# A change to a kernel

A Trainium2 kernel in Tile for eight cores. Each change is traced through the code before it is run; then its result is given, and at the end why.

## The inputs

From the reference program:

~~~python
D_MODEL = 1024
BATCH = 1
SEQ = 1024
DEPTH = 2
CHUNK = 64
HEAD_DIM = 64
N_HEADS = D_MODEL // HEAD_DIM
A_BLOCK = 128
A_GROUP_CH = 128
A_WIDTH = D_MODEL
A_GROUPS = A_WIDTH // A_GROUP_CH
B_HEADS = N_HEADS
IDX_HEADS = 8
IDX_DIM = 64
TOPK_MAX = 256
Q_BLOCK = 128
C_HEADS = N_HEADS
C_KV_HEADS = N_HEADS // 8
WINDOW = 128
WINDOW_CHUNKS = WINDOW // CHUNK
N_BUCKETS = 32
MAX_DISTANCE = 128
D_FF = 4 * D_MODEL
EPS = 1e-6
N_EVEN = (DEPTH + 1) // 2
N_ODD = DEPTH // 2
EVEN_IN_WIDTHS = (A_WIDTH, A_WIDTH, B_HEADS * HEAD_DIM, HEAD_DIM, HEAD_DIM,
                  IDX_HEADS * IDX_DIM, IDX_DIM, IDX_HEADS)
EVEN_OUT_WIDTH = A_WIDTH + B_HEADS * HEAD_DIM
ODD_IN_WIDTH = C_HEADS * HEAD_DIM + 2 * C_KV_HEADS * HEAD_DIM
kernel_name = "hybrid_streaming_gmlp_dsa_swa_block"
_drawn_inputs = setup_float32
def setup_float32(seed: int = 0) -> dict:
    key = jax.random.key(0)
    ks = jax.random.split(key, 16)
    f32 = jnp.float32
    nrm = lambda k, shape, scale: jax.random.normal(k, shape, f32) * scale
    return {
        "x": nrm(ks[0], (BATCH, SEQ, D_MODEL), 1.0),
        "rel_bias": nrm(ks[1], (N_BUCKETS, N_HEADS), 0.5),
        "norm_g": 1.0 + nrm(ks[2], (DEPTH, 4, D_MODEL), 0.05),
        "ffn_w1": nrm(ks[3], (DEPTH, D_MODEL, D_FF), D_MODEL ** -0.5),
        "ffn_w2": nrm(ks[4], (DEPTH, D_FF, D_MODEL), D_FF ** -0.5),
        "ab_w_in": nrm(ks[5], (N_EVEN, D_MODEL, sum(EVEN_IN_WIDTHS)), D_MODEL ** -0.5),
        "ab_w_out": nrm(ks[6], (N_EVEN, EVEN_OUT_WIDTH, D_MODEL), EVEN_OUT_WIDTH ** -0.5),
        "a_w_s": nrm(ks[7], (N_EVEN, A_GROUPS, A_BLOCK, A_BLOCK), A_BLOCK ** -0.5),
        "a_b_s": 1.0 + nrm(ks[8], (N_EVEN, A_GROUPS, A_BLOCK), 0.01),
        "a_ln_g": 1.0 + nrm(ks[9], (N_EVEN, A_WIDTH), 0.05),
        "a_ln_b": nrm(ks[10], (N_EVEN, A_WIDTH), 0.02),
        "c_w_in": nrm(ks[11], (N_ODD, D_MODEL, ODD_IN_WIDTH), D_MODEL ** -0.5),
        "c_w_out": nrm(ks[12], (N_ODD, C_HEADS * HEAD_DIM, D_MODEL), (C_HEADS * HEAD_DIM) ** -0.5),
        "c_sinks": nrm(ks[13], (N_ODD, C_HEADS), 1.0),
    }
def setup_float32(seed=0):
    import zlib
    import numpy as np
    out = dict(_drawn_inputs(seed))
    spreads = {}
    factors = {}
    for name, (base, spread) in spreads.items():
        noise = np.random.default_rng([zlib.crc32(name.encode()), seed]).standard_normal(out[name].shape)
        drawn = base * np.exp(spread * noise) if base else spread * noise
        out[name] = __import__('jax').numpy.asarray(drawn.astype(out[name].dtype))
    for name, factor in factors.items():
        out[name] = (out[name] * factor).astype(out[name].dtype)
    return out
def setup_inputs():
    return {k: jnp.asarray(v).astype(jnp.bfloat16) for k, v in setup_float32(0).items()}
~~~

## The kernel

This version passes the check below.

~~~python
import math
from contextlib import ExitStack
import ml_dtypes
import numpy as np
import concourse.bass as bass
from concourse import mybir
BF = mybir.dt.bfloat16
F32 = mybir.dt.float32
ACT = mybir.ActivationFunctionType
ALU = mybir.AluOpType
AX = mybir.AxisListType
NEG = -30000.0
NEG2 = -65536.0
BIG = -1.0e30
EPS = 1e-6
NIT = 10
DEPTH_DMA = 3
GATE = 13
RG = [list(range(8))]
def input_shard_spec():
    return {"x": (None, ("core_a", "core_b", "hbm"), None)}
def _bucket_onehot():
    rel = np.arange(-255, 128)
    n = np.abs(rel)
    nf = np.maximum(n, 1).astype(np.float32)
    large = 8 + (np.log(nf / np.float32(8)) / np.float32(math.log(16.0)) * np.float32(8)).astype(np.int32)
    large = np.minimum(large, 15)
    b = np.where(rel > 0, 16, 0) + np.where(n < 8, n, large)
    oh = np.zeros((32, 384), np.float32)
    oh[b, np.arange(383)] = 1.0
    oh[15, :383] -= 1.0
    return oh.astype(ml_dtypes.bfloat16)
def kernel(tc, ins, outs):
    nc = tc.nc
    out = outs[0]
    bf = lambda a: np.ascontiguousarray(a).astype(ml_dtypes.bfloat16)
    SYNC = mybir.DependencyInfo(mybir.DependencyClass.Sync, mybir.DependencyReason.DATA)
    c_id = nc.inline_tensor(bf(np.concatenate([np.eye(128), np.eye(128)[::-1]], axis=1)), name="c_id")
    c_oh = nc.inline_tensor(_bucket_onehot(), name="c_oh")
    pm = np.zeros((1, 1792), np.float32)
    pm[:, :896] = BIG
    c_pm = nc.inline_tensor(bf(pm), name="c_pm")
    hm = np.zeros((1, 8 * 64), np.float32)
    hm[:, :64] = NEG
    c_hm = nc.inline_tensor(bf(hm), name="c_hm")
    sel10 = np.zeros((8, 8, 128), np.float32)
    for g in range(8):
        sel10[g, g] = 1.0
    c_sel = nc.inline_tensor(bf(sel10.reshape(8, 1024)), name="c_sel")
    pw = 3.0 ** -np.arange(1, NIT + 2)
    pw = np.concatenate([pw, np.stack([-2 * pw, -pw], axis=1).reshape(-1)]).astype(np.float32)[None]
    c_pw = nc.inline_tensor(pw, name="c_pw")
    vec_d = nc.dram_tensor("vec_d", [16, 384], BF)
    x = ins["x"]
    kpn = lambda w: w.rearrange("(k p) n -> p k n", p=128)
    w3 = kpn(ins["ab_w_in"][0])
    wo3 = kpn(ins["ab_w_out"][0])
    c3 = kpn(ins["c_w_in"][0])
    co3 = kpn(ins["c_w_out"][0])
    ng = ins["norm_g"]
    ET = mybir.EngineType
    es = ExitStack()
    early = ExitStack()
    attn = ExitStack()
    with es, tc.manual_schedule(engines={ET.PE, ET.Activation, ET.DVE, ET.Pool, ET.SP}):
        pool = lambda name, bufs=1, st=es, **k: st.enter_context(tc.sbuf_pool(name=name, bufs=bufs, **k))
        cp = pool("const")
        ap = pool("act")
        wr = pool("wring", 6)
        psA = es.enter_context(tc.psum_pool(name="psA", bufs=2))
        psB = es.enter_context(tc.psum_pool(name="psB", bufs=2))
        psC = es.enter_context(tc.psum_pool(name="psC", bufs=2))
        ep = pool("early", 1, early)
        rings = [wr] * 6
        state = {"n": 0}
        wdmas = []
        def big():
            return psA.tile([128, 1024], F32, name="big")
        def bank(dt=F32):
            return psB.tile([128, 512 if dt == F32 else 1024], dt, name="bank" + ("f" if dt == F32 else "b"), tag="bank")
        def small():
            return psC.tile([128, 512], F32, name="small")
        def wdma(o, i):
            d = nc.sync.dma_start(out=o, in_=i)
            if len(wdmas) >= DEPTH_DMA:
                tc.add_manual_dep(d.ins, wdmas[-DEPTH_DMA].ins.name, SYNC, reason="weight load pacing")
            if state.get("after"):
                state["after"][1] -= 1
                tc.add_manual_dep(d.ins, state["after"][0].ins.name, SYNC, reason="exchange first")
                if not state["after"][1]:
                    state["after"] = None
            wdmas.append(d)
        def load_w(src):
            t = rings[state["n"] % len(rings)].tile([128, 8, 1024], BF, name="w")
            state["n"] += 1
            for k in range(0, 8, 2):
                wdma(t[:, k:k + 2, :], src[:, k:k + 2, :])
            return t
        xt = ap.tile([128, 1024], BF, name="xt")
        nc.sync.dma_start(out=xt[:], in_=x[0])
        mhalf = cp.tile([128, 1], F32, name="mhalf")
        nc.vector.memset(mhalf[:], -0.5)
        junkV = cp.tile([128, 1024], BF, name="junkV")
        nc.vector.memset(junkV[:, 0:256], 0.5)
        warm = cp.tile([128, 1], F32, name="warm")
        nc.scalar.activation(warm[:], mhalf[:], ACT.Gelu)
        ngr = ep.tile([64, 128], BF, name="ngr")
        nc.scalar.dma_start(out=ngr[:], in_=ng.rearrange("l i (k p) -> (l i k) p", p=128))
        idf = cp.tile([128, 256], BF, name="idf")
        nc.sync.dma_start(out=idf[:], in_=c_id[:, :])
        ident, flip = idf[:, 0:128], idf[:, 128:256]
        widx = ep.tile([128, 8, 712], BF, name="widx", tag="widx")
        wdma(widx[:, :, 0:128], w3[:, :, 3072:3200])
        wdma(widx[:, :, 640:712], w3[:, :, 3712:3784])
        wdma(widx[:, :, 128:640], w3[:, :, 3200:3712])
        onesf = cp.tile([128, 128], F32, name="onesf")
        nc.vector.memset(onesf[:], 1.0)
        mine = ep.tile([128, 322], BF, name="mine")
        nc.vector.memset(mine[:, 320:322], 1.0)
        adm = ep.tile([128, 1024], BF, name="adm")
        nc.vector.memset(adm[:, 896:1024], 0.0)
        nc.vector.memset(adm[0:64, 960:1024], BIG)
        NPW = 3 * (NIT + 1)
        pwt = ep.tile([128, NPW], F32, name="pwt")
        nc.gpsimd.dma_start(out=pwt[:], in_=c_pw[0:1, :].to_broadcast([128, NPW]))
        oh = ep.tile([32, 384], BF, name="oh")
        nc.gpsimd.dma_start(out=oh[:], in_=c_oh[:, :])
        rb = ep.tile([32, 16], BF, name="rb")
        nc.gpsimd.dma_start(out=rb[:], in_=ins["rel_bias"][:, :])
        skb = cp.tile([128, 2, 16], BF, name="skb")
        G = ep.tile([128, 15, 322], BF, name="G")
        junkA = cp.tile([128, 1024], BF, name="junkA")
        def col(name, bufs=2, n=1):
            return cp.tile([128, n], F32, name=name, bufs=bufs)
        def rpow(v):
            r = col("rpow", 3)
            nc.gpsimd.tensor_tensor(out=r[:], in0=v, in1=mhalf[:], op=ALU.pow)
            return r
        def meansq(src, name):
            s = col(name)
            n = src.shape[1]
            nc.scalar.activation(junkA[:, 0:n], src, ACT.Square, scale=1.0 / 32.0, accum_out=s[:])
            return s
        def row_scale(r, p):
            dg = ap.tile([128, 128], F32, name="dg")
            nc.vector.tensor_scalar(out=dg[:], in0=ident, scalar1=r[:], scalar2=None, op0=ALU.mult)
            nc.tensor.matmul(p[:, 0:128], lhsT=onesf[:], rhs=dg[:], start=True, stop=True)
            return p
        def keep_warm(n):
            p = bank()
            for _ in range(n):
                nc.tensor.matmul(p[:, 0:256], lhsT=junkV[:, 0:128], rhs=junkV[:, 0:256], start=True, stop=True)
        keep_warm(12)
        ms = meansq(xt[:], "msx")
        vv = col("vv")
        nc.vector.tensor_scalar(out=vv[:], in0=ms[:], scalar1=EPS, scalar2=None, op0=ALU.add)
        gpb = bank(BF)
        nc.tensor.transpose(gpb[:, 0:64], ngr[:], ident[0:64, 0:64])
        gT = cp.tile([128, 64], F32, name="gT")
        nc.vector.tensor_copy(gT[:], gpb[:, 0:64])
        gcol = lambda l, i: gT[:, (l * 4 + i) * 8:(l * 4 + i) * 8 + 8]
        def transpose_half(src, n):
            t = bank(BF)
            for k in range(4):
                nc.tensor.transpose(t[:, k * 128:(k + 1) * 128], src[:, n * 512 + k * 128:n * 512 + (k + 1) * 128], ident)
            return t
        def evac_half(t, dst, n, g, ks=4):
            t3 = t[:, 0:512].rearrange("p (k q) -> p k q", k=4)
            if ks:
                nc.vector.tensor_tensor(out=dst[:, n * 4:n * 4 + ks, :], in0=t3[:, 0:ks, :], in1=g[:, n * 4:n * 4 + ks].unsqueeze(2).to_broadcast([128, ks, 128]), op=ALU.mult)
            for k in range(ks, 4):
                nc.scalar.activation(dst[:, n * 4 + k, :], t3[:, k, :], ACT.Copy, scale=g[:, n * 4 + k:n * 4 + k + 1])
        xT = ap.tile([128, 8, 128], BF, name="xT", bufs=2)
        tt = [transpose_half(xt[:], n) for n in range(2)]
        evac_half(tt[0], xT, 0, gcol(0, 0))
        evac_half(tt[1], xT, 1, gcol(0, 0), 2)
        r0 = rpow(vv[:])
        nc.gpsimd.memset(G[:, 0:7, :], 0.0)
        pk = small()
        for which, c0 in ((0, 0), (1, 640)):
            for half in range(2):
                for k in range(8):
                    nc.tensor.matmul(pk[half * 64:half * 64 + 64, which * 128:which * 128 + 128], lhsT=widx[:, k, c0:c0 + 64], rhs=xT[:, k, :], start=k == 0, stop=k == 7)
        for k in range(8):
            nc.tensor.matmul(pk[:, 256:320], lhsT=xT[:, k, :], rhs=widx[:, k, 64:128], start=k == 0, stop=k == 7)
        rps = row_scale(r0, small())
        rB = ep.tile([128, 128], F32, name="rB0")
        nc.vector.tensor_copy(rB[:], rps[:, 0:128])
        nc.vector.tensor_tensor(out=mine[:, 0:256].rearrange("p (a c) -> p a c", a=2), in0=pk[:, 0:256].rearrange("p (a c) -> p a c", a=2), in1=rB[:].unsqueeze(1).to_broadcast([128, 2, 128]), op=ALU.mult)
        mlast = nc.vector.tensor_scalar(out=mine[:, 256:320], in0=pk[:, 256:320], scalar1=r0[:], scalar2=None, op0=ALU.mult)
        state["after"] = [mlast, DEPTH_DMA]
        with tc.collective(replica_groups=RG, shared_outs=[G[:, 7:15, :]], sems=1) as cc:
            (recv,) = cc.sems
            inc = cc.remote_dma_broadcast_einops(G[:, 7:15, :], mine[:], remote_sem=recv, repeat="R p f -> S p R f")
            cc.wait_inc(recv, inc, acquire=[G[:, 7:15, :]])
        iqT = ep.tile([128, 4, 128], BF, name="iqT")
        ps = small()
        for k in range(8):
            nc.tensor.matmul(ps[:, 0:8], lhsT=xT[:, k, :], rhs=widx[:, k, 704:712], start=k == 0, stop=k == 7)
        iw = ep.tile([128, 8], F32, name="iw")
        nc.vector.tensor_copy(iw[:], ps[:, 0:8])
        diag = ep.tile([128, 8, 128], BF, name="diag")
        for hh in range(8):
            nc.vector.tensor_scalar(out=diag[:, hh, :], in0=ident, scalar1=iw[:, hh:hh + 1], scalar2=None, op0=ALU.mult)
        ps = small()
        for m in range(4):
            for k in range(8):
                nc.tensor.matmul(ps[:, m * 128:(m + 1) * 128], lhsT=widx[:, k, 128 + m * 128:256 + m * 128], rhs=xT[:, k, :], start=k == 0, stop=k == 7)
        keep_warm(12)
        nc.scalar.copy(iqT[:], ps[:].rearrange("p (m q) -> p m q", m=4))
        pid = nc.sync.partition_id()
        nc.sync.dma_start(out=adm[:, 0:896], in_=c_pm[0:1, bass.ds(pid * 128, 896)].to_broadcast([128, 896]))
        hmt = cp.tile([128, 64], BF, name="hmt")
        nc.sync.dma_start(out=hmt[:], in_=c_hm[0:1, bass.ds(pid * 64, 64)].to_broadcast([128, 64]))
        wq_v = load_w(w3[:, :, 1024:2048])
        D = {}
        D["gm"] = gm = ep.tile([128, 5, 1024], BF, name="gm", tag="widx")
        D["ug"], D["vh"], D["sv"] = gm[:, 2, :], gm[:, 3, :], gm[:, 4, :]
        nc.sync.dma_start(out=gm[:, 0, :], in_=ins["a_ln_g"][0:1, :].to_broadcast([128, 1024]))
        nc.sync.dma_start(out=gm[:, 1, :], in_=ins["a_ln_b"][0:1, :].to_broadcast([128, 1024]))
        wq_u = load_w(w3[:, :, 0:1024])
        wq_q = load_w(w3[:, :, 2048:3072])
        pidv = nc.vector.partition_id()
        ikT = ep.tile([128, 8, 128], BF, name="ikT")
        nc.vector.tensor_copy(ikT[:], G[:, bass.ds(pidv, 8), 128:256])
        xnT = ap.tile([128, 8, 128], BF, name="xT", bufs=2)
        nc.gpsimd.tensor_tensor(out=xnT[:], in0=xT[:], in1=rB[:].unsqueeze(1).to_broadcast([128, 8, 128]), op=ALU.mult)
        selt = ep.tile([8, 8, 128], BF, name="selt")
        nc.gpsimd.dma_start(out=selt[:], in_=c_sel.rearrange("a (b c) -> a b c", b=8))
        wsr = ep.tile([128, 8, 128], BF, name="wsr")
        nc.gpsimd.dma_start(out=wsr[:], in_=ins["a_w_s"][0].rearrange("g t s -> t g s"))
        bsr = ep.tile([8, 128], BF, name="bsr")
        nc.gpsimd.dma_start(out=bsr[:], in_=ins["a_b_s"][0])
        nc.gpsimd.dma_start(out=skb[:, 0, :], in_=ins["c_sinks"][0].unsqueeze(0).to_broadcast([128, 16]))
        nc.gpsimd.dma_start(out=skb[:, 1, :], in_=ins["rel_bias"][15].unsqueeze(0).to_broadcast([128, 16]))
        pidg = nc.gpsimd.partition_id()
        kT = ap.tile([128, 2, 8, 128], BF, name="kT")
        nc.gpsimd.memset(kT[64:128, 0], 0.0)
        nc.gpsimd.memset(kT[0:64, 1], 0.0)
        for half in range(2):
            nc.gpsimd.tensor_copy(kT[half * 64:half * 64 + 64, half], G[half * 64:half * 64 + 64, bass.ds(pidg, 8), 0:128])
        Vx = ap.tile([128, 8, 65], BF, name="Vx")
        nc.gpsimd.tensor_copy(Vx[:], G[:, bass.ds(pidg, 8), 256:321])
        scp = [psA.tile([128, 512], F32, name="scp", tag="big") for _ in range(2)]
        rlt = {}
        def iqk(hp):
            rls = [ep.tile([128, 1024], BF, name="rl", bufs=4) for _ in range(2)]
            for n in range(2):
                bs = [bank(), bank()] if n == 0 else [small(), small()]
                for e in range(2):
                    nc.tensor.matmul(bs[e][:], lhsT=iqT[e * 64:e * 64 + 64, hp, :], rhs=ikT[e * 64:e * 64 + 64, n * 4:n * 4 + 4, :], start=True, stop=True)
                nc.scalar.activation(rls[0][:, n * 512:(n + 1) * 512], bs[0][:], ACT.Relu)
                nc.vector.tensor_scalar(out=rls[1][:, n * 512:(n + 1) * 512], in0=bs[1][:], scalar1=0.0, scalar2=None, op0=ALU.max)
            rlt[hp] = rls
        def iacc(hp):
            for n in range(2):
                for e in range(2):
                    hh = hp * 2 + e
                    nc.tensor.matmul(scp[n][:], lhsT=diag[:, hh, :], rhs=rlt[hp][e][:, n * 512:(n + 1) * 512], start=hh == 0, stop=hh == 7)
        iqk(0)
        for hp in range(4):
            if hp < 3:
                iqk(hp + 1)
            iacc(hp)
        mn2 = ep.tile([128, 2], F32, name="mn2")
        mx2 = ep.tile([128, 2], F32, name="mx2")
        mn, mx = (ep.tile([128, 1], F32, name=n_) for n_ in ("mn", "mx"))
        sc = ep.tile([128, 1024], F32, name="sc")
        for n in range(2):
            sl = slice(n * 512, (n + 1) * 512)
            nc.vector.tensor_reduce(out=mn2[:, n:n + 1], in_=scp[n][:], axis=AX.X, op=ALU.min)
            nc.vector.tensor_tensor_reduce(out=sc[:, sl], in0=scp[n][:], in1=adm[:, sl], scale=1.0, scalar=-3.0e38, op0=ALU.add, op1=ALU.max, accum_out=mx2[:, n:n + 1])
        nc.vector.tensor_tensor(out=mn[:], in0=mn2[:, 0:1], in1=mn2[:, 1:2], op=ALU.min)
        nc.vector.tensor_tensor(out=mx[:], in0=mx2[:, 0:1], in1=mx2[:, 1:2], op=ALU.max)
        wd = ep.tile([128, 1], F32, name="wd")
        nc.vector.tensor_tensor(out=wd[:], in0=mx[:], in1=mn[:], op=ALU.subtract)
        ab = ep.tile([128, 1], F32, name="ab")
        nc.vector.scalar_tensor_tensor(out=ab[:], in0=mn[:], scalar=-1.0, in1=mx[:], op0=ALU.mult, op1=ALU.max)
        nc.vector.tensor_scalar(out=ab[:], in0=ab[:], scalar1=1e-5, scalar2=1e-20, op0=ALU.mult, op1=ALU.add)
        nc.vector.scalar_tensor_tensor(out=wd[:], in0=wd[:], scalar=1.001, in1=ab[:], op0=ALU.mult, op1=ALU.add)
        sp = ep.tile([128, NPW], F32, name="sp")
        nc.vector.tensor_scalar(out=sp[:], in0=pwt[:, 0:NPW], scalar1=wd[:], scalar2=None, op0=ALU.mult)
        spn = lambda it: sp[:, NIT + 1 + 2 * it:NIT + 3 + 2 * it]
        nc.vector.tensor_tensor(out=wd[:], in0=mn[:], in1=wd[:], op=ALU.add)
        tt_ = col("tt_", 2, 2)
        nc.vector.tensor_scalar(out=tt_[:], in0=spn(0), scalar1=wd[:], scalar2=None, op0=ALU.add)
        lo, hi = ep.tile([128, 1], F32, name="lo"), ep.tile([128, 1], F32, name="hi")
        def proj(wt):
            p = big()
            for n in range(2):
                for k in range(8):
                    nc.tensor.matmul(p[:, n * 512:(n + 1) * 512], lhsT=xnT[:, k, :], rhs=wt[:, k, n * 512:(n + 1) * 512], start=k == 0, stop=k == 7)
            return p
        def f_bias():
            vps = small()
            nc.tensor.matmul(vps[0:16, 0:384], lhsT=rb[:], rhs=oh[:], start=True, stop=True)
            vec = ep.tile([16, 384], BF, name="vec")
            nc.scalar.copy(vec[:], vps[0:16, 0:384])
            nc.gpsimd.dma_start(out=vec_d[:, :], in_=vec[:])
        def f_bias2():
            D["Bt"] = Bt = cp.tile([128, 16, 256], BF, name="Bt")
            src = bass.AP(tensor=vec_d[:, :].tensor, offset=0, ap=[[1, 128], [384, 16], [1, 256]])
            nc.gpsimd.dma_start(out=Bt[:], in_=src)
        def f_v():
            vp = proj(wq_v)
            D["vg"] = vg = ep.tile([128, 1024], F32, name="vg", tag="f4")
            nc.scalar.activation(vg[:], vp[:], ACT.Gelu)
        def f_v2():
            vg = D["vg"]
            st = ep.tile([128, 2, 6], F32, name="st")
            for n in range(2):
                nc.vector.bn_stats(st[:, n, :], vg[:, n * 512:(n + 1) * 512])
            mv = ep.tile([128, 2], F32, name="mv")
            nc.vector.bn_aggr(mv[:], st[:])
            ve = col("ve")
            nc.vector.tensor_scalar(out=ve[:], in0=mv[:, 1:2], scalar1=EPS, scalar2=None, op0=ALU.add)
            rv = rpow(ve[:])
            nb = col("nb")
            nc.gpsimd.tensor_tensor(out=nb[:], in0=mv[:, 0:1], in1=rv[:], op=ALU.mult)
            nc.gpsimd.tensor_scalar(out=D["vh"], in0=vg[:], scalar1=rv[:], scalar2=nb[:], op0=ALU.mult, op1=ALU.subtract)
        def f_u():
            up = proj(wq_u)
            nc.scalar.activation(D["ug"], up[:], ACT.Gelu)
        def f_ln():
            nc.gpsimd.tensor_tensor(out=D["vh"], in0=D["vh"], in1=D["gm"][:, 0, :], op=ALU.mult)
            nc.gpsimd.tensor_tensor(out=D["vh"], in0=D["vh"], in1=D["gm"][:, 1, :], op=ALU.add)
        def f_ws():
            D["wsT"] = wsT = ep.tile([128, 8, 128], BF, name="wsT")
            tp = bank(BF)
            for g in range(8):
                nc.tensor.transpose(tp[:, g * 128:(g + 1) * 128], wsr[:, g, :], ident)
            nc.scalar.copy(wsT[:], tp[:].rearrange("p (g t) -> p g t", g=8))
            nc.gpsimd.memset(wsT[64:128, :, 0:64], 0.0)
        def f_q():
            D["qT"] = qT = ap.tile([128, 8, 128], BF, name="qT", tag="qT")
            for m2 in range(2):
                ps = small()
                for m in range(4):
                    c0 = (m2 * 4 + m) * 128
                    for k in range(8):
                        nc.tensor.matmul(ps[:, m * 128:(m + 1) * 128], lhsT=wq_q[:, k, c0:c0 + 128], rhs=xnT[:, k, :], start=k == 0, stop=k == 7)
                nc.scalar.activation(qT[:, m2 * 4:m2 * 4 + 4, :], ps[:].rearrange("p (m q) -> p m q", m=4), ACT.Copy, scale=0.125)
        def f_sv():
            svp = big()
            for n in range(2):
                nc.tensor.matmul(svp[:, n * 512:(n + 1) * 512], lhsT=bsr[:], rhs=selt[0:8, n * 4:n * 4 + 4, :], start=True, stop=False)
                for g in range(4):
                    c0 = (n * 4 + g) * 128
                    nc.tensor.matmul(svp[:, c0:c0 + 128], lhsT=D["wsT"][:, n * 4 + g, :], rhs=D["vh"][:, c0:c0 + 128], start=False, stop=g == 3)
            nc.scalar.copy(D["sv"], svp[:])
            nc.gpsimd.tensor_tensor(out=D["sv"], in0=D["sv"], in1=D["ug"], op=ALU.mult)
        def f_aT():
            D["aT"] = aT = ap.tile([128, 8, 128], BF, name="xT", bufs=2)
            for n in range(2):
                t = transpose_half(D["sv"], n)
                nc.scalar.copy(aT[:, n * 4:n * 4 + 4, :], t[:, 0:512].rearrange("p (k q) -> p k q", k=4))
        def f_mixa():
            map_ = [small(), small()]
            for n in range(2):
                for k in range(8):
                    nc.tensor.matmul(map_[n][:], lhsT=D["aT"][:, k, :], rhs=wo_a[:, k, n * 512:(n + 1) * 512], start=k == 0, stop=k == 7)
            D["mixa"] = ap.tile([128, 1024], BF, name="mixa", tag="mixa")
            for n in range(2):
                nc.scalar.copy(D["mixa"][:, n * 512:(n + 1) * 512], map_[n][:])
        gB = cp.tile([128, 4, 1024], BF, name="gB")
        wo_a = load_w(wo3[:, 0:8, :])
        wo_b = load_w(wo3[:, 8:16, :])
        for j in range(4):
            nc.sync.dma_start(out=gB[:, j, :], in_=ng[j // 2, 1 + 2 * (j % 2):2 + 2 * (j % 2), :].to_broadcast([128, 1024]))
        fills = [[f_bias, f_v], [f_v2, f_ws], [f_bias2, f_u], [f_ln], [], [], [], [f_sv], [f_q], [f_aT]]
        for it in range(NIT):
            s = sp[:, it:it + 1]
            last = it == NIT - 1
            c1, c2 = col("c1"), col("c2")
            nc.scalar.activation(junkA[:], sc[:], ACT.Sign, bias=tt_[:, 1:2], scale=-1.0, accum_out=c2[:])
            nc.vector.tensor_scalar(out=junkV[:], in0=sc[:], scalar1=tt_[:, 0:1], scalar2=None, op0=ALU.is_lt, op1=ALU.add, accum_out=c1[:])
            bb_ = col("bb_", 2, 2)
            if last:
                nc.vector.tensor_tensor(out=bb_[:, 0:1], in0=tt_[:, 0:1], in1=s, op=ALU.subtract)
            else:
                nc.vector.tensor_scalar(out=bb_[:], in0=spn(it + 1), scalar1=tt_[:, 0:1], scalar2=None, op0=ALU.add)
            uu, dd = col("uu"), col("dd")
            nc.vector.tensor_scalar(out=uu[:], in0=c1[:], scalar1=768.0, scalar2=None, op0=ALU.is_le)
            nc.vector.scalar_tensor_tensor(out=dd[:], in0=c2[:], scalar=512.0, in1=uu[:], op0=ALU.is_le, op1=ALU.add)
            if last:
                nc.vector.scalar_tensor_tensor(out=lo[:], in0=s, scalar=dd[:], in1=bb_[:, 0:1], op0=ALU.mult, op1=ALU.add)
                nc.vector.tensor_tensor(out=hi[:], in0=lo[:], in1=s, op=ALU.add)
            else:
                tt_ = col("tt_", 2, 2)
                nc.vector.scalar_tensor_tensor(out=tt_[:], in0=s.to_broadcast([128, 2]), scalar=dd[:], in1=bb_[:], op0=ALU.mult, op1=ALU.add)
            for f in fills[it]:
                f()
        qT, Bt = D["qT"], D["Bt"]
        Lt, mlt = {}, {}
        def dsa_qk(hh):
            L = Lt[hh] = big()
            for n in range(2):
                nc.tensor.matmul(L[:, n * 512:(n + 1) * 512], lhsT=qT[:, hh // 2, :], rhs=kT[:, hh % 2, n * 4:n * 4 + 4, :], start=True, stop=n == 0)
            nc.tensor.matmul(L[:, 768:1024], lhsT=flip, rhs=Bt[:, hh, :], start=False, stop=True)
        nsel = ep.tile([128, 1], F32, name="nsel")
        nc.scalar.activation(junkA[:], sc[:], ACT.Sign, bias=hi[:], scale=-1.0, accum_out=nsel[:])
        nc.scalar.activation(warm[:], mhalf[:], ACT.Exp)
        dsa_qk(0)
        dsa_qk(1)
        f_mixa()
        mixa = D["mixa"]
        aa = ep.tile([128, 1024], BF, name="rl", bufs=4)
        nc.vector.tensor_scalar(out=aa[:], in0=sc[:], scalar1=hi[:], scalar2=NEG2, op0=ALU.is_lt, op1=ALU.mult)
        bb = ep.tile([128, 1024], BF, name="rl", bufs=4)
        nc.vector.tensor_scalar(out=bb[:], in0=sc[:], scalar1=lo[:], scalar2=NEG2, op0=ALU.is_lt, op1=ALU.mult)
        pf = ep.tile([128, 1024], F32, name="pf", tag="f4")
        nc.vector.tensor_tensor_scan(out=pf[:], data0=aa[:], data1=bb[:], initial=0.0, op0=ALU.add, op1=ALU.subtract)
        kk = ep.tile([128, 1], F32, name="kk")
        nc.vector.tensor_scalar(out=kk[:], in0=nsel[:], scalar1=-0.5 * NEG2, scalar2=(256 - 512 + 0.25) * -NEG2, op0=ALU.mult, op1=ALU.add)
        madd = ap.tile([128, 1024], BF, name="madd", tag="madd")
        nc.vector.scalar_tensor_tensor(out=madd[:], in0=pf[:], scalar=kk[:], in1=bb[:], op0=ALU.add, op1=ALU.min)
        nc.vector.tensor_tensor(out=madd[:], in0=madd[:], in1=aa[:], op=ALU.max)
        sink = cp.tile([128, 16], F32, name="sink")
        nc.gpsimd.tensor_sub(sink[:], skb[:, 0, :], skb[:, 1, :])
        early.close()
        wr2 = pool("wring2", 2, es, reuse_waits="tile")
        rings[:] = [wr] * 6 + [wr2] * 2
        state["n"] = 5
        at = pool("attn", 2, attn, reuse_waits="tile")
        bo = ap.tile([128, 1024], BF, name="bo")
        bT = ap.tile([128, 8, 128], BF, name="xT", bufs=2)
        Pt, PTt = {}, {}
        def dsa_ml(hh):
            ml = at.tile([128, 1024], F32, name="ml")
            nmx = col("nmx", 4)
            nc.vector.tensor_tensor_reduce(out=ml[:], in0=Lt[hh][:], in1=madd[:], scale=-1.0, scalar=3.0e38, op0=ALU.add, op1=ALU.min, accum_out=nmx[:])
            mlt[hh] = (ml, nmx)
        def dsa_exp(hh):
            ml, nmx = mlt[hh]
            P = Pt[hh] = at.tile([128, 1024], BF, name="P")
            nc.scalar.activation(P[:], ml[:], ACT.Exp, bias=nmx[:], scale=-1.0)
        def dsa_t(hh):
            tp = bank(BF)
            for b in range(8):
                nc.tensor.transpose(tp[:, b * 128:(b + 1) * 128], Pt[hh][:, b * 128:(b + 1) * 128], ident)
            PT = PTt[hh] = at.tile([128, 1024], BF, name="PT")
            if hh % 2 == 0 or hh == 7:
                nc.scalar.copy(PT[:], tp[:])
            else:
                nc.vector.tensor_copy(PT[:], tp[:])
        ovs = {}
        def dsa_pv(hh):
            hq, j = hh // 4, hh % 4
            if j == 0:
                ovs[hq] = small()
            ov = ovs[hq]
            for b in range(8):
                nc.tensor.matmul(ov[:, j * 65:j * 65 + 65], lhsT=PTt[hh][:, b * 128:(b + 1) * 128], rhs=Vx[:, b, :], start=b == 0, stop=b == 7)
            if j == 3:
                o3 = ov[:, 0:260].rearrange("p (j d) -> p j d", j=4)
                rc = col("rc", 2, 4)
                nc.vector.reciprocal(rc[:].unsqueeze(2), o3[:, :, 64:65])
                nc.vector.tensor_tensor(out=bo[:, hq * 256:(hq + 1) * 256].rearrange("p (j d) -> p j d", j=4), in0=o3[:, :, 0:64], in1=rc[:].unsqueeze(2).to_broadcast([128, 4, 64]), op=ALU.mult)
        def dsa_bT(hq):
            tb = bank(BF)
            for k in range(2):
                nc.tensor.transpose(tb[:, k * 128:(k + 1) * 128], bo[:, hq * 256 + k * 128:hq * 256 + (k + 1) * 128], ident)
            nc.scalar.copy(bT[:, hq * 2:hq * 2 + 2, :], tb[:, 0:256].rearrange("p (k q) -> p k q", k=2))
        for hh in range(2):
            dsa_ml(hh)
            dsa_exp(hh)
        for hh in range(16):
            if hh < 14:
                dsa_qk(hh + 2)
                dsa_ml(hh + 2)
            dsa_t(hh)
            if hh < 14:
                dsa_exp(hh + 2)
            if hh % 4 == 3 and hh > 4:
                dsa_bT(hh // 4 - 1)
            if hh:
                dsa_pv(hh - 1)
        mp = [psA.tile([128, 512], F32, name="mph", tag="big") for _ in range(2)]
        def wo_b_part(ks):
            for n in range(2):
                for k in ks:
                    nc.tensor.matmul(mp[n][:], lhsT=bT[:, k, :], rhs=wo_b[:, k, n * 512:(n + 1) * 512], start=False, stop=k == 7)
        for n in range(2):
            nc.tensor.matmul(mp[n][:], lhsT=ident, rhs=mixa[:, n * 512:(n + 1) * 512], start=True, stop=False)
        wo_b_part(range(2))
        dsa_pv(15)
        wo_b_part(range(2, 6))
        dsa_bT(3)
        wo_b_part(range(6, 8))
        attn.close()
        lp = pool("late", 1, es, reuse_waits="tile")
        def post(ps_, gb, extra):
            tg = lp.tile([128, 1024], F32, name="tg", tag="f4", bufs=2)
            a = meansq(ps_[0][:], "pA")
            b = meansq(ps_[1][:], "pB")
            for n in range(2):
                sl = slice(n * 512, (n + 1) * 512)
                nc.vector.tensor_tensor(out=tg[:, sl], in0=ps_[n][:], in1=gb[:, sl], op=ALU.mult)
            vv = col("vv")
            nc.vector.scalar_tensor_tensor(out=vv[:], in0=a[:], scalar=extra, in1=b[:], op0=ALU.add, op1=ALU.add)
            keep_warm(20)
            return tg, rpow(vv[:])
        def residual_T(tg, r, h, g):
            xb = ap.tile([128, 1024], BF, name="xbf")
            dst = ap.tile([128, 8, 128], BF, name="xT", bufs=2)
            tt = []
            for n in range(2):
                sl = slice(n * 512, (n + 1) * 512)
                nc.vector.scalar_tensor_tensor(out=xb[:, sl], in0=tg[:, sl], scalar=r[:], in1=h[:, sl], op0=ALU.mult, op1=ALU.add)
                tt.append(transpose_half(xb[:], n))
            evac_half(tt[0], dst, 0, g)
            evac_half(tt[1], dst, 1, g, 2)
            a, b = meansq(xb[:, 0:512], "mA"), meansq(xb[:, 512:1024], "mB")
            me = col("me")
            nc.vector.scalar_tensor_tensor(out=me[:], in0=a[:], scalar=EPS, in1=b[:], op0=ALU.add, op1=ALU.add)
            h2 = ap.tile([128, 1024], F32, name="h", bufs=2)
            return h2, dst, me
        def residual(h2, tg, r, h):
            nc.vector.scalar_tensor_tensor(out=h2[:], in0=tg[:], scalar=r[:], in1=h[:], op0=ALU.mult, op1=ALU.add)
        def ffn(xT, w1, w2, side=()):
            fp = [small(), small()]
            hts = {}
            def up(j):
                b_ = bank()
                for m in range(4):
                    c0 = (j % 2) * 512 + m * 128
                    for k in range(8):
                        nc.tensor.matmul(b_[:, m * 128:(m + 1) * 128], lhsT=w1[j // 2][:, k, c0:c0 + 128], rhs=xT[:, k, :], start=k == 0, stop=k == 7)
                rl = lp.tile([128, 512], F32, name="frl", tag="f4", bufs=2)
                nc.vector.tensor_scalar(out=rl[:], in0=b_[:], scalar1=0.0, scalar2=None, op0=ALU.max)
                hT = hts[j] = lp.tile([128, 512], BF, name="hT", tag="b2", bufs=4)
                nc.scalar.activation(hT[:], rl[:], ACT.Square)
            def down(j):
                for n in range(2):
                    for m in range(4):
                        kt = j * 4 + m
                        nc.tensor.matmul(fp[n][:], lhsT=hts[j][:, m * 128:(m + 1) * 128], rhs=w2[kt // 8][:, kt % 8, n * 512:(n + 1) * 512], start=kt == 0, stop=kt == 31)
            up(0)
            for j in range(8):
                if j < 7:
                    up(j + 1)
                if j < len(side):
                    side[j]()
                down(j)
            return fp
        def ffn_weights(l):
            w1, w2 = [], []
            for j in range(4):
                w1.append(load_w(kpn(ins["ffn_w1"][l])[:, :, j * 1024:(j + 1) * 1024]))
                w2.append(load_w(kpn(ins["ffn_w2"][l])[:, j * 8:(j + 1) * 8, :]))
            return w1, w2
        def ffn_eps(me):
            e4 = col("e4")
            nc.vector.scalar_tensor_tensor(out=e4[:], in0=me[:], scalar=EPS, in1=me[:], op0=ALU.mult, op1=ALU.mult)
            return e4
        tg, r = post(mp, gB[:, 0, :], EPS)
        w1, w2 = ffn_weights(0)
        h, xT, me = residual_T(tg, r, xt, gcol(0, 2))
        residual(h, tg, r, xt)
        e4 = ffn_eps(me)
        Bc = lp.tile([128, 16, 128], BF, name="Bc")
        nc.gpsimd.tensor_copy(Bc[0:64, :, :], Bt[0:64, :, 128:256])
        nc.gpsimd.tensor_copy(Bc[64:128, :, 0:64], Bt[64:128, :, 128:192])
        nc.gpsimd.tensor_tensor(out=Bc[64:128, :, 64:128], in0=Bt[64:128, :, 64:128], in1=hmt[64:128, :].unsqueeze(1).to_broadcast([64, 16, 64]), op=ALU.add)
        mine2 = lp.tile([128, 258], BF, name="mine2")
        v3 = mine2[:, 128:258].rearrange("p (j d) -> p j d", j=2)
        nc.gpsimd.memset(v3[:, :, 64:65], 1.0)
        G2 = lp.tile([128, 9, 258], BF, name="G2")
        nc.gpsimd.memset(G2[:, 0, :], 0.0)
        fp = ffn(xT, w1, w2)
        wk = ap.tile([128, 8, 128], BF, name="wk", tag="madd")
        wdma(wk[:], c3[:, :, 1024:1152])
        wv = ap.tile([128, 8, 128], BF, name="wv", tag="mixa")
        wdma(wv[:], c3[:, :, 1152:1280])
        wcq = load_w(c3[:, :, 0:1024])
        wco = load_w(co3)
        late_w = len(wdmas)
        w1, w2 = ffn_weights(1)
        late_pieces = wdmas[late_w:]
        tg, r = post(fp, gB[:, 1, :], e4[:])
        hp_ = h
        h, xT, me = residual_T(tg, r, hp_, gcol(1, 0))
        r2 = rpow(me[:])
        pk = small()
        for k in range(8):
            nc.tensor.matmul(pk[:, 0:128], lhsT=wk[:, k, :], rhs=xT[:, k, :], start=k == 0, stop=k == 7)
        for k in range(8):
            nc.tensor.matmul(pk[:, 128:256], lhsT=xT[:, k, :], rhs=wv[:, k, :], start=k == 0, stop=k == 7)
        qT2 = ap.tile([128, 8, 128], BF, name="qT2", tag="qT")
        def q_proj(kv, ps):
            for m in range(4):
                for k in range(8):
                    nc.tensor.matmul(ps[:, m * 128:(m + 1) * 128], lhsT=wcq[:, k, (kv * 4 + m) * 128:(kv * 4 + m + 1) * 128], rhs=xT[:, k, :], start=k == 0, stop=k == 7)
        def q_evac(kv, ps):
            nc.vector.scalar_tensor_tensor(out=qT2[:, kv * 4:kv * 4 + 4, :], in0=ps[:].rearrange("p (m q) -> p m q", m=4), scalar=0.125, in1=rB[:].unsqueeze(1).to_broadcast([128, 4, 128]), op0=ALU.mult, op1=ALU.mult)
        pq = [small(), bank()]
        q_proj(0, pq[0])
        rps = row_scale(r2, bank())
        rB = lp.tile([128, 128], F32, name="rB")
        nc.vector.tensor_copy(rB[:], rps[:, 0:128])
        kdB = lp.tile([128, 2, 128], BF, name="kdB")
        for kv in range(2):
            for half in range(2):
                nc.vector.tensor_tensor(out=kdB[half * 64:half * 64 + 64, kv, :], in0=pk[kv * 64:kv * 64 + 64, 0:128], in1=rB[kv * 64:kv * 64 + 64, :], op=ALU.mult)
        nc.vector.tensor_copy(mine2[:, 0:128].rearrange("p (j c) -> p j c", j=2), kdB[:, :, 64:128])
        mlast = nc.vector.tensor_scalar(out=v3[:, :, 0:64], in0=pk[:, 128:256].rearrange("p (j d) -> p j d", j=2), scalar1=r2[:], scalar2=None, op0=ALU.mult)
        for d in late_pieces[GATE:GATE + DEPTH_DMA]:
            tc.add_manual_dep(d.ins, mlast.ins.name, SYNC, reason="exchange first")
        with tc.collective(replica_groups=RG, shared_outs=[G2[:, 1:9, :]], sems=1) as cc:
            (recv,) = cc.sems
            inc = cc.remote_dma_broadcast_einops(G2[:, 1:9, :], mine2[:], remote_sem=recv, repeat="R p f -> S p R f")
            cc.wait_inc(recv, inc, acquire=[G2[:, 1:9, :]])
        q_proj(1, pq[1])
        q_evac(0, pq[0])
        kdA = lp.tile([128, 2, 128], BF, name="kdA")
        nc.vector.tensor_copy(kdA[:, :, 0:64], kdB[:, :, 0:64])
        Va = lp.tile([128, 130], BF, name="Va")
        nc.gpsimd.tensor_copy(Va[0:64, :], mine2[0:64, 128:258])
        q_evac(1, pq[1])
        Ls = [big(), big()]
        for kv in range(2):
            for par in range(2):
                nc.tensor.matmul(Ls[kv][:, par * 512:(par + 1) * 512], lhsT=flip, rhs=Bc[:, kv * 8 + par:kv * 8 + 8:2, :], start=True, stop=True)
        def swa_qk(kv, c, kk_):
            for j in range(4):
                for par in range(2):
                    o = par * 64
                    nc.tensor.matmul(Ls[kv][c * 64:c * 64 + 64, (par * 4 + j) * 128:(par * 4 + j + 1) * 128], lhsT=qT2[o:o + 64, kv * 4 + j, c * 64:c * 64 + 64], rhs=kk_[o:o + 64, kv, :], start=False, stop=True, skip_group_check=True)
        swa_qk(0, 1, kdB)
        nc.vector.tensor_copy(kdA[:, :, 64:128], G2[:, bass.ds(pidv, 1), 0:128].rearrange("p a (j c) -> p (a j) c", j=2))
        nc.gpsimd.tensor_copy(Va[64:128, :], G2[64:128, bass.ds(pidg, 1), 128:258].rearrange("p a c -> p (a c)"))
        swa_qk(0, 0, kdA)
        swa_qk(1, 1, kdB)
        swa_qk(1, 0, kdA)
        keep_warm(16)
        bo2 = ap.tile([128, 1024], BF, name="bo")
        b4 = bo2[:].rearrange("p (h d) -> p h d", d=64)
        skp = sink[:].rearrange("p (v j a) -> p v a j", v=2, a=2)
        pes, sks = [], []
        for kv in range(2):
            L3 = Ls[kv][:].rearrange("p (j c) -> p j c", j=8)
            sk = skp[:, kv]
            mx8 = col("mx8", 2, 8)
            m24 = mx8[:].rearrange("p (a j) -> p a j", a=2)
            nc.vector.tensor_reduce(out=mx8[:], in_=L3, axis=AX.X, op=ALU.max)
            nc.vector.tensor_tensor(out=m24, in0=m24, in1=sk, op=ALU.max)
            sb = lp.tile([128, 1032], F32, name="sb", tag="f4", bufs=2)
            pe = lp.tile([128, 1032], BF, name="pe", tag="b2", bufs=4)
            pes.append(pe)
            nc.vector.tensor_tensor(out=sb[:, 0:1024].rearrange("p (j c) -> p j c", j=8), in0=L3, in1=mx8[:].unsqueeze(2).to_broadcast([128, 8, 128]), op=ALU.subtract)
            nc.vector.tensor_tensor(out=sb[:, 1024:1032].rearrange("p (a j) -> p a j", a=2), in0=sk, in1=m24, op=ALU.subtract)
            if kv == 0:
                nc.scalar.activation(pe[:], sb[:], ACT.Exp)
        bT = ap.tile([128, 8, 128], BF, name="xT", bufs=2)
        for kv in range(2):
            pe = pes[kv]
            if kv == 1:
                nc.scalar.activation(pe[:], sb[:], ACT.Exp)
            tp = bank(BF)
            for j in range(8):
                nc.tensor.transpose(tp[:, j * 128:(j + 1) * 128], pe[:, j * 128:(j + 1) * 128], ident)
            keep_warm(6)
            PT = lp.tile([128, 1024], BF, name="PT2", tag="b2", bufs=4)
            nc.scalar.copy(PT[:, 0:512], tp[:, 0:512])
            if kv == 0:
                nc.scalar.copy(PT[:, 512:1024], tp[:, 512:1024])
            else:
                nc.vector.tensor_copy(PT[:, 512:1024], tp[:, 512:1024])
            for par in range(2):
                ov = small()
                for j in range(4):
                    c0 = (par * 4 + j) * 128
                    nc.tensor.matmul(ov[0:64, j * 65:(j + 1) * 65], lhsT=PT[:, c0:c0 + 64], rhs=Va[:, kv * 65:kv * 65 + 65], start=True, stop=True)
                    nc.tensor.matmul(ov[64:128, j * 65:(j + 1) * 65], lhsT=PT[:, c0 + 64:c0 + 128], rhs=mine2[:, 128 + kv * 65:193 + kv * 65], start=True, stop=True)
                o3 = ov[:, 0:260].rearrange("p (j d) -> p j d", j=4)
                den = col("den", 2, 4)
                nc.vector.tensor_tensor(out=den[:].unsqueeze(2), in0=o3[:, :, 64:65], in1=pe[:, 1024 + par * 4:1028 + par * 4].unsqueeze(2), op=ALU.add)
                nc.vector.reciprocal(den[:], den[:])
                nc.vector.tensor_tensor(out=b4[:, kv * 8 + par:kv * 8 + 8:2, :], in0=o3[:, :, 0:64], in1=den[:].unsqueeze(2).to_broadcast([128, 4, 64]), op=ALU.mult)
            keep_warm(6)
        residual(h, tg, r, hp_)
        for kv in range(2):
            t = transpose_half(bo2[:], kv)
            t3 = t[:, 0:512].rearrange("p (k q) -> p k q", k=4)
            if kv == 0:
                nc.scalar.copy(bT[:, 0:4, :], t3)
            else:
                nc.vector.tensor_copy(bT[:, 4:8, :], t3)
        mp = [small(), small()]
        for n in range(2):
            for k in range(8):
                nc.tensor.matmul(mp[n][:], lhsT=bT[:, k, :], rhs=wco[:, k, n * 512:(n + 1) * 512], start=k == 0, stop=k == 7)
        tg, r = post(mp, gB[:, 2, :], EPS)
        hp_ = h
        h, xT, me = residual_T(tg, r, hp_, gcol(1, 2))
        residual(h, tg, r, hp_)
        e4 = ffn_eps(me)
        fp = ffn(xT, w1, w2)
        tg, r = post(fp, gB[:, 3, :], e4[:])
        ho = ap.tile([128, 1024], BF, name="xbf")
        nc.vector.scalar_tensor_tensor(out=ho[:], in0=tg[:], scalar=r[:], in1=h[:], op0=ALU.mult, op1=ALU.add)
        every = wr.tile([128, 8, 1024], BF, name="w")
        with tc.collective(replica_groups=RG, shared_outs=[every[:]], sems=1) as cc:
            (recv,) = cc.sems
            inc = cc.remote_dma_broadcast_einops(every[:], ho[:], remote_sem=recv, repeat="R p f -> S p R f")
            cc.wait_inc(recv, inc, acquire=[every[:]])
        nc.sync.dma_start(out=out[0].rearrange("(r p) f -> p r f", p=128), in_=every[:])
~~~

## The check

Each version is built for the chip and then run in the instruction-level simulator with its race detector on. The run must end, and the outputs must be finite and agree with the reference within bounds. A version can fail by a data race, a semaphore race, a deadlock, NaN or inf, wrong values, a read of memory that it has not written, or a refusal by the build. The simulator fills memory that was never written with NaN and refuses most reads of bytes that still belong to an earlier tile. Tile gives a tile its slot at its first write; tiles of one tag take their slots in the order in which the code first writes them, while other ready work may be reordered; a deadlock over slots is found when the kernel is built.

## Change 1, to the kernel above

~~~diff
--- before.py
+++ after.py
@@ -4,6 +4,8 @@
 import numpy as np
 import concourse.bass as bass
 from concourse import mybir
+from concourse.libnrt import PhysicalAddress
+from concourse.replica_groups import get_dma_mask_from_physical, logical_to_physical_core_id
 BF = mybir.dt.bfloat16
 F32 = mybir.dt.float32
 ACT = mybir.ActivationFunctionType
@@ -696,12 +698,29 @@
         residual(h, tg, r, hp_)
         e4 = ffn_eps(me)
         fp = ffn(xT, w1, w2)
-        tg, r = post(fp, gB[:, 3, :], e4[:])
-        ho = ap.tile([128, 1024], BF, name="xbf")
-        nc.vector.scalar_tensor_tensor(out=ho[:], in0=tg[:], scalar=r[:], in1=h[:], op0=ALU.mult, op1=ALU.add)
         every = wr.tile([128, 8, 1024], BF, name="w")
-        with tc.collective(replica_groups=RG, shared_outs=[every[:]], sems=1) as cc:
-            (recv,) = cc.sems
-            inc = cc.remote_dma_broadcast_einops(every[:], ho[:], remote_sem=recv, repeat="R p f -> S p R f")
-            cc.wait_inc(recv, inc, acquire=[every[:]])
-        nc.sync.dma_start(out=out[0].rearrange("(r p) f -> p r f", p=128), in_=every[:])
+        nc.gpsimd.memset(every[:], 0.0)
+        o3 = out[0].rearrange("(r p) f -> p r f", p=128)
+        with tc.collective(replica_groups=RG, shared_outs=[every[:]], sems=2) as cc:
+            tg, r = post(fp, gB[:, 3, :], e4[:])
+            ho = ap.tile([128, 1024], BF, name="xbf")
+            for n in range(2):
+                sl = slice(n * 512, (n + 1) * 512)
+                nc.vector.scalar_tensor_tensor(out=ho[:, sl], in0=tg[:, sl], scalar=r[:], in1=h[:, sl], op0=ALU.mult, op1=ALU.add)
+            for arm in tc.SwitchCoreId([ET.Pool], n=128):
+                rank = arm.logical % 8
+                phys = lambda r_: logical_to_physical_core_id(arm.logical - rank + r_, arm.node_id_4)
+                to = PhysicalAddress.from_phys(phys(0), node_id=arm.node_id_4)
+                masks = [get_dma_mask_from_physical(phys(r_), phys(0)) for r_ in range(1, 8)]
+                if rank:
+                    for n in range(2):
+                        sl = slice(n * 512, (n + 1) * 512)
+                        cc.remote_dma(every[:, rank, sl], ho[:, sl], remote_sem=cc.sems[n], pid=to.pnc, routing_id=to.rid, dma_engine_mask=masks[rank - 1])
+                else:
+                    cc.wait_entry_barrier(synchronizes=[every[:]])
+                    for n in range(2):
+                        cc.wait_inc(cc.sems[n], sum(bin(m).count("1") for m in masks), acquire=[every[:, :, n * 512:(n + 1) * 512]])
+        nc.sync.dma_start(out=o3[:, 0, :], in_=ho[:])
+        for n in range(2):
+            sl = slice(n * 512, (n + 1) * 512)
+            nc.sync.dma_start(out=o3[:, 1:8, sl], in_=every[:, 1:8, sl])
~~~

### Trace

1. Hunks in order.
 - Two imports: `PhysicalAddress`, and `get_dma_mask_from_physical` with `logical_to_physical_core_id`.
 - `every` (pool `wr`, name `w`, [128, 8, 1024] BF) is created before `post`, and Pool zeroes it.
 - `o3` is rebound to a DRAM view of the output.
 - The last collective takes `sems=2` and now encloses `post` and the computation of `ho`, the latter in two halves.
 - The eight-way broadcast becomes a switch on Pool: ranks 1 to 7 send two halves of `ho` to rank 0, and rank 0 waits.
 - The output store becomes one DMA for row block 0 from `ho` and two for blocks 1 to 7 from `every`.

2. Slot of `every`. The `wr` ring has six slots, and `load_w` cycles over eight entries, six in `wr` and two in `wr2`. After `state["n"] = 5`, layer 0's FFN takes entries 5, 6, 7, 0, 1, 2, 3, 4. Then `wcq` takes 5, `wco` takes 6, and layer 1 takes 7, 0, 1, 2, 3, 4, 5, 6. The oldest live `wr` tile at the end is entry 0, layer 1's `w2[0]`, last read by `down(1)` (kt 8 belongs to `w2[1]`, so in fact `down(0)` and `down(1)` cover kt 0 to 7). The memset is the slot's next first write and waits for those matmuls. Could it block the FFN through Pool's queue? The FFN uses PE, DVE and ACT (`up`, `down`), with no Pool instruction, and Pool's later work in code order, `rpow` in `post` among it, follows the FFN anyway. No cycle is formed.

3. Size. `every` is 8*1024*2 = 16384 bytes per partition, the same tile in the same ring as before. No space grows. The memset is on SBUF with a BF tile, which GpSimd may write.

4. `ho` in halves. Trip n=0 has `sl` = 0:512, trip n=1 has 512:1024. `tg[:, sl]` is written by `post` for both halves, `r` is the [128, 1] power result, and `h` is layer 1's residual, written in full by `residual`. Every byte of each half of `ho` is written before that half is sent. The tag `xbf` has one buffer, whose earlier tile `xb` was last read by transposes, `meansq` and nothing later; `residual` reads `tg`, not `xb`. The slot is free in time.

5. Can the senders overwrite rank 0's `every` while the memset or the old weights are still there? `shared_outs=[every[:]]` declares the tile to the collective, and the memset is traced before the `with`, so the declaration follows a write to the same tile. The passing broadcast likewise has no printed entry wait in its own lines; the entry protocol is attached to the remote operation. Rank 0 sends nothing and has an explicit `cc.wait_entry_barrier(synchronizes=[every[:]])`. Whether `cc.remote_dma` includes the sender's wait is not printed, so no fault can be shown here. On the receiver, the ready signal must come after the memset through the tile's dependencies.

6. Semaphore arithmetic. For rank r, each half goes with `dma_engine_mask=masks[rank - 1]`, where `masks[i]` is built from `phys(i+1)` to `phys(0)`. Rank 1 uses `masks[0]`, rank 4 `masks[3]`, rank 7 `masks[6]`. Rank 0 builds the same list and waits for the sum of the seven popcounts. The Trainium skill states that each participating engine posts its own +1 after its data, so one send adds its mask's popcount, and the seven senders together add exactly the awaited sum. With a popcount of 16, for example, the total would be 112. No proper subset of senders can reach the sum, so the wait holds until all seven have landed.

7. Could the two halves mix their counts? Half 0 increments `cc.sems[0]`, half 1 `cc.sems[1]`, once per sender. The skill's hazard of two in-flight DMAs sharing a semaphore concerns passing a wait below the total of all in-flight increments; here each wait is for the full total. Closed by the full sum.

8. Destinations. Rank r writes `every[:, r, sl]`: rank 1 block 1, rank 7 block 7, disjoint by rank and half. Block 0 is written by nobody remote. Rank 0 reads only `every[:, 1:8, sl]` and takes block 0 from `ho`, so all eight blocks of its output are right. `acquire` covers both halves, so the SP stores are ordered after the Pool waits.

9. Other ranks. Their `every` is untouched by peers, so blocks 1 to 7 of their output hold zeros, and block 0 holds their own rows. Is that a wrong output? Their copies of `out` are finite but incomplete. Which core's copy is compared is not printed; `input_shard_spec` names only `x`. The memset serves those ranks alone, keeping their reads initialised, which fits an output taken from rank 0. A shared `out` is unlikely, since the earlier version wrote all of it from every core with no order between them.

10. Names. `o3` was last used for `ov` views in the window attention, and `dsa_pv` has its own local, so rebinding harms nothing. `r_` does not clobber `r`. `phys` is called within its own arm, so late binding of `rank` is harmless. `keep_warm` inside the collective uses `bank()`, touching no remote memory. The added DMAs from `ho` only read it, beside the remote reads.

11. Weighing. No certain race, count error or uninitialised read is found. The riskiest access is the remote write into rank 0's `every`; its read is closed by `cc.wait_inc(cc.sems[n], sum(...), acquire=...)`, and its start rests on the collective's entry protocol. The remaining doubt is a comparison of the copies on ranks 1 to 7, which would give wrong values. The forecast is a pass.

Verdict before the run: it passes the check (chance of passing: 71 in 100).

### Result

The version passed the check.

## Why change 1 passed

A near version read memory that it had not written, or went out of bounds:

~~~text
concourse.bass_interp.WorkerFailure: Worker process crashed during simulation: 2 (exit code 1), 3 (exit code 1), 4 (exit code 1), 5 (exit code 1), 6 (exit code 1), 7 (exit code 1), 8 (exit code 1)
Worker 2 raised RuntimeError: Attempt to read data for sbuf tensor w_2659 (id: 331) accessed memory that's potentially conflicting with
- w_1793 (line 96, id: 258)
(The other workers' errors are in this exception's `raised`, and on stderr.)
~~~

From that version to this one:

~~~diff
--- before.py
+++ after.py
@@ -699,12 +699,13 @@
         e4 = ffn_eps(me)
         fp = ffn(xT, w1, w2)
-        tg, r = post(fp, gB[:, 3, :], e4[:])
-        ho = ap.tile([128, 1024], BF, name="xbf")
         every = wr.tile([128, 8, 1024], BF, name="w")
+        nc.gpsimd.memset(every[:], 0.0)
         o3 = out[0].rearrange("(r p) f -> p r f", p=128)
-        for n in range(2):
-            sl = slice(n * 512, (n + 1) * 512)
-            nc.vector.scalar_tensor_tensor(out=ho[:, sl], in0=tg[:, sl], scalar=r[:], in1=h[:, sl], op0=ALU.mult, op1=ALU.add)
         with tc.collective(replica_groups=RG, shared_outs=[every[:]], sems=2) as cc:
+            tg, r = post(fp, gB[:, 3, :], e4[:])
+            ho = ap.tile([128, 1024], BF, name="xbf")
+            for n in range(2):
+                sl = slice(n * 512, (n + 1) * 512)
+                nc.vector.scalar_tensor_tensor(out=ho[:, sl], in0=tg[:, sl], scalar=r[:], in1=h[:, sl], op0=ALU.mult, op1=ALU.add)
             for arm in tc.SwitchCoreId([ET.Pool], n=128):
                 rank = arm.logical % 8
@@ -712,9 +713,9 @@
                 to = PhysicalAddress.from_phys(phys(0), node_id=arm.node_id_4)
                 masks = [get_dma_mask_from_physical(phys(r_), phys(0)) for r_ in range(1, 8)]
-                for n in range(2):
-                    sl = slice(n * 512, (n + 1) * 512)
-                    if rank:
+                if rank:
+                    for n in range(2):
+                        sl = slice(n * 512, (n + 1) * 512)
                         cc.remote_dma(every[:, rank, sl], ho[:, sl], remote_sem=cc.sems[n], pid=to.pnc, routing_id=to.rid, dma_engine_mask=masks[rank - 1])
-                if not rank:
+                else:
                     cc.wait_entry_barrier(synchronizes=[every[:]])
                     for n in range(2):
~~~

The easiest break was on ranks 1 to 7. Each core issues `nc.sync.dma_start(out=o3[:, 1:8, sl], in_=every[:, 1:8, sl])`, but `cc.remote_dma` writes only into rank 0's `every`. Ranks 1 to 7 would therefore read a slot that nothing on them had written as `every`. `nc.gpsimd.memset(every[:], 0.0)`, in every core's common code, is that first write.

The near version lacks the memset. Its message lists workers 2 to 8, seven of eight, and says that the read of `w_2659` conflicts with `w_1793`, "line 96", likely an older weight tile of the `wr` ring. Worker 1, likely rank 0, is not listed. The other differing lines move `post` and `ho` inside the collective and regroup the sends, which adds no write to those bytes. The rule is the check's own: most reads of bytes that still belong to an earlier tile are refused, this DMA's among them.

On rank 0, `cc.wait_inc` runs nothing; the later SP stores of `every` wait for the announced count, the sum of seven mask popcounts. Ranks 1 to 7 announce nothing in their arms, and the join pads them up to that total, so their stores go through. The memset precedes the collective, which likely keeps the remote writes behind it; the run reports no race.

On a chip. No chip run of this version is shown, and a pass in the simulator leaves that open.

The trace in hindsight. Step 9 decided it: the memset keeps reads on ranks 1 to 7 initialised. Step 11 ranked rank 0's remote write as riskiest instead, though the near version's failure lay on the other workers.

False: step 8, "the SP stores are ordered after the Pool waits". `cc.wait_inc` executes no Pool wait; the stores themselves wait for the count. Step 6, "the wait holds until all seven have landed", has the same error, while its sum and 7*16 = 112 stand.

Step 5 left the sender's entry wait open as not printed, and step 9 left open which copy is compared. The pass settles that no race was detected and, likely, that the zeros in blocks 1 to 7 on the other ranks are not compared.

To carry over. When an all-to-all exchange becomes a gather to one core, check on every other core that the tile still read by common code has a local first write.
